# A change to a kernel

A Trainium2 kernel in Tile. Each change is traced through the code before it is run; then its result is given, and at the end why.

## The inputs

From the reference program:

~~~python
D_MODEL = 1024
BATCH = 1
SEQ = 512
DEPTH = 1
HEAD_DIM = D_MODEL // 16
RET_HEADS = 8
NSA_HEADS = 8
NSA_KV_GROUPS = 2
HEADS_PER_GROUP = NSA_HEADS // NSA_KV_GROUPS
RET_WIDTH = RET_HEADS * HEAD_DIM
NSA_WIDTH = NSA_HEADS * HEAD_DIM
MIX_WIDTH = RET_WIDTH + NSA_WIDTH
KV_WIDTH = NSA_KV_GROUPS * HEAD_DIM
RET_CHUNK = 128
RET_ROPE_BASE = 10000.0
NSA_ROPE_BASE = 500000.0
ROPE_DIM = HEAD_DIM // 4
CMP_BLOCK = 32
CMP_STRIDE = 16
CMP_HIDDEN = 256
SLC_BLOCK = 64
SLC_TOPK = 16
WINDOW = 512
NSA_QBLK = 64
NEG = -1e30
BIG = 1e9
EPS = 1e-6
SPLITS = (RET_WIDTH, RET_WIDTH, RET_WIDTH, RET_WIDTH, NSA_WIDTH, 6 * KV_WIDTH, 3 * NSA_HEADS, NSA_WIDTH)
PROJ_WIDTH = sum(SPLITS)
CHUNK = 64
HEAD_DIM_2 = 64
H_SB = 8
H_CH = 8
W_SB = H_SB * HEAD_DIM_2
W_CH = H_CH * HEAD_DIM_2
MIX_WIDTH_2 = W_SB + W_CH
LOOKBACK = 8
BAND = (LOOKBACK + 1) * CHUNK
REL_CLIP = 128
Q_BLOCK = 128
D_FF = 2816
PLE_DIM = 256
NEG_INF = -1e30
_drawn_inputs = setup_inputs
def setup_inputs(seed=0):
    out = dict(first_inputs(seed))
    for name, value in second_inputs(seed + 1).items():
        if name != "x":
            out[name + "_2"] = value
    return out
def setup_inputs(seed=0):
    import zlib
    import numpy as np
    out = dict(_drawn_inputs(seed))
    spreads = {}
    factors = {'g_post': 2.729,
     'cmp_pe_k': 8.0,
     'cmp_w1_k': 2.773,
     'cmp_w2_k': 2.838,
     'cmp_pe_v': 4.865,
     'rel_bias_2': 8.0,
     'g_ffn2_pre_2': 2.855,
     'g_ffn2_post_2': 4.161}
    for name, (base, spread) in spreads.items():
        noise = np.random.default_rng([zlib.crc32(name.encode()), seed]).standard_normal(out[name].shape)
        drawn = base * np.exp(spread * noise) if base else spread * noise
        out[name] = __import__('jax').numpy.asarray(drawn.astype(out[name].dtype))
    for name, factor in factors.items():
        out[name] = (out[name] * factor).astype(out[name].dtype)
    return out
~~~

## The kernel

This version passes the check below. Parts that the changes do not touch are left out, as marked.

~~~python
import math
from contextlib import ExitStack
import numpy as np
import concourse.bass as bass
import concourse.tile as tile
from concourse import mybir
from concourse.bass_utils import run_bass_kernel_spmd as _run
F32 = mybir.dt.float32
F32R = mybir.dt.float32r
I32 = mybir.dt.int32
AF = mybir.ActivationFunctionType
ALU = mybir.AluOpType
AX = mybir.AxisListType
PSUM = bass.MemoryType.PSUM
P = 128
SEQ = 512
D = 1024
NT = SEQ // P
HD = 64
D_FF = 2816
# ... lines 21 to 29 stand in the diff
    if a.shape[1] < 1024:
        a = np.concatenate([a, np.zeros((P, 1024 - a.shape[1]), np.float32)], axis=1)
    return a
def _nsa_perm():
    return np.concatenate([np.arange(h * HD, (h + 1) * HD) for p in range(4) for h in (p, p + 4)])
def weight_items():
    items = []
    def tm(name, src, cols, nks, rows=None):
        k0 = 0
        for i, nk in enumerate(nks):
            def f(inp, k0=k0, nk=nk):
                w = inp[src][0]
                if rows is not None:
                    w = w[rows]
                return _tm(w, cols, k0, nk)
            items.append(((name, i), f))
            k0 += nk
    r = np.arange
    two = [2] * 4
    perm = _nsa_perm()
    for part in (1, 0):
        for h in range(2):
            c0 = part * D + h * 512
# ... lines 53 to 62 stand in the diff
                w = inp[s][0][i * 512:(i + 1) * 512]
                return w.reshape(4, P, 256).transpose(1, 0, 2).reshape(P, 1024)
            items.append((("w1" + which, i), f))
    def f2(inp):
        a = np.stack([inp["cmp_w2_" + s][0].reshape(2, P, HD) for s in "kv"])
# ... lines 68 to 73 stand in the diff
    for i in range(4):
        tm(("rg", i), "w_in", r(1536 + i * P, 1536 + (i + 1) * P), [8])
    for i in range(4):
        tm(("ng", i), "w_in", 3352 + perm[i * P:(i + 1) * P], [8])
    out_rows = np.concatenate([np.arange(512), 512 + perm])
# ... lines 79 to 109 left out
def const_tables():
    a = np.zeros((P, C1_W), np.float32)
# ... lines 112 to 118 stand in the diff
    gq = np.exp(t[:, None] * lg[None, :]) * HD ** -0.5
    gk = np.exp(-t[:, None] * lg[None, :])
    a[:, 896:928] = gq.reshape(NT, P, 8).transpose(1, 0, 2).reshape(P, 32)
# ... lines 122 to 128 stand in the diff
    a[:, 1128] = (i >= 31)
    a[:, 1129] = -0.5
    b = np.zeros((P, C2_W), np.float32)
# ... lines 132 to 138 stand in the diff
    f = lambda s: np.asarray(inp[s])
    host = {k: np.asarray(v) for k, v in inp.items()}
    out = {"wpack": np.stack([fn(host) for _, fn in ITEMS])}
    out["x"] = f("x")[0]
    out["ct"] = np.ascontiguousarray(f("c")[0].reshape(8, P).T)
# ... lines 144 to 155 left out
    rb = f("rel_bias_2")[0]
# ... lines 157 to 164 left out
class Prog:
    def __init__(self, ctx, nc, tc, a, out, dbg=None, stop=None):
        self.nc, self.tc, self.a, self.out = nc, tc, a, out
# ... lines 168 to 174 stand in the diff
        self.split_at = 0
        self.get_at = 0
        self.raw = {}
        self.hl = {}
        self.RA, self.SA = 6, 2
    def name(self, s):
        self.n += 1
        return f"{s}_{self.n}"
    def U(self, shape, dt=F32, s="u"):
        return self.sb.tile(shape, dt, name=self.name(s), tag="u", bufs=N_UNITS)
    def S(self, shape, dt=F32, s="s"):
        return self.sb.tile(shape, dt, name=self.name(s), tag="s", bufs=N_SMALL)
    def T(self, shape, dt=F32, s="t", bufs=12):
        return self.sb.tile(shape, dt, name=self.name(s), tag="t", bufs=bufs)
# ... lines 189 to 196 stand in the diff
            self.nc.sync.dma_start(t, self.a["wpack"][self.dma_at])
            self.raw[self.dma_at] = t
            self.dma_at += 1
# ... lines 200 to 221 left out
    def mm3(self, out, ah, al, bh, bl, start, stop):
        mm = self.nc.tensor.matmul
        mm(out, ah, bh, start=start, stop=False)
        mm(out, ah, bl, start=False, stop=False)
        mm(out, al, bh, start=False, stop=stop)
    def tm_group(self, name, nks, lhs, banks, ncols=512, tail=0, done=None):
        toks = list(range(len(banks)))
        nk_all = sum(nks)
        k = 0
        def one(it, kk, kg, t):
            h, l = it
            ah, al = lhs(kg, t)
            c = slice(kk * ncols, (kk + 1) * ncols)
            self.mm3(banks[t][:, :ncols], ah, al, h[:, c], l[:, c], kg == 0, kg == nk_all - 1)
        n = len(nks)
        for i in range(n - tail):
            it = self.get((name, i))
            for kk in range(nks[i]):
                for t in toks:
                    one(it, kk, k + kk, t)
                    yield
            k += nks[i]
        if tail:
            its = [self.get((name, i)) for i in range(n - tail, n)]
            for t in toks:
                kg = k
                for it, nk in zip(its, nks[n - tail:]):
                    for kk in range(nk):
                        one(it, kk, kg, t)
                        kg += 1
                        yield
                if done:
                    done(t)
        elif done:
            for t in toks:
                done(t)
    def fm_tile(self, name, xh, xl, bank, c0=0, c1=512, it=None):
# ... lines 259 to 261 left out
        mm = self.nc.tensor.matmul
# ... lines 263 to 269 left out
    def bank_transpose(self, src, xh, xl, t):
        nc = self.nc
        for q in range(2):
            b = self.B("tp")
            for j in range(4):
                k = 4 * q + j
                nc.tensor.transpose(b[:, j * P:(j + 1) * P], src[:, k * P:(k + 1) * P], self.ident)
            for u in range(2):
                hv = xh[2 * q + u][:, :, t * P:(t + 1) * P]
                lv = xl[2 * q + u][:, :, t * P:(t + 1) * P]
                bv = b[:, u * 256:(u + 1) * 256].rearrange("p (k c) -> p k c", k=2)
                nc.scalar.activation(hv, bv, AF.Copy)
                nc.vector.tensor_tensor(lv, bv, hv.bitcast(F32), op=ALU.subtract)
    def new_x(self):
        return ([self.U([P, 2, 512], F32R, "xh") for _ in range(4)], [self.U([P, 2, 512], F32R, "xl") for _ in range(4)])
    def row(self, s, off=0):
        t = self.U([P, 1024], F32, "row")
        src = self.a[s]
        self.nc.gpsimd.dma_start(t, bass.AP(tensor=src.tensor, offset=src.offset + off, ap=[[0, P], [1, 1024]]))
        return t
    def rstd(self, ss, n, eps=EPS):
        r = self.T([P, 1])
        self.nc.gpsimd.tensor_scalar(r, ss, 1.0 / n, eps, op0=ALU.mult, op1=ALU.add)
        r2 = self.T([P, 1])
        self.nc.gpsimd.tensor_tensor(r2, r, self.nh, op=ALU.pow)
        return r2
# ... lines 296 to 300 left out
        b.ss = self.T([P, NT, 4], F32, "ss")
        b.fg, b.x, b.xn, b.r = {}, {}, {}, {}
        b.xh = b.xl = None
        return b
    def post_half(self, b, t, h, bank, gate=None):
# ... lines 306 to 309 left out
        junk = self.S([P, 512], F32, "junk")
        nc.scalar.activation(junk, src, AF.Square, accum_out=b.ss[:, t, h:h + 1])
        nc.vector.tensor_tensor(b.fg[t][:, h * 512:(h + 1) * 512], src, b.grow[:, h * 512:(h + 1) * 512], op=ALU.mult)
    def post_stage(self, b, t, stage):
# ... lines 314 to 318 left out
        elif stage == 2:
# ... lines 320 to 328 left out
            junk = b.fg[t]
# ... lines 330 to 350 left out
    def load_x(self, b):
        for t in range(NT):
            b.x[t] = self.U([P, 1024], F32, "xres")
            self.nc.gpsimd.dma_start(b.x[t], b.xsrc(t))
# ... lines 355 to 362 left out
        for _ in group(done):
# ... lines 364 to 370 left out
def run_all(g):
    for _ in g:
        pass
def weave(main, fill, ratio=1.0):
    acc = 0.0
    for n in main:
        acc += ratio * (1 if n is None else n)
        while acc >= 1.0:
            acc -= 1.0
            next(fill, None)
def chain(*gs):
    for g in gs:
        yield from g
def bview(ap, shape):
    return ap.to_broadcast(shape)
class Part1(Prog):
    def load_consts(self):
# ... lines 388 to 395 stand in the diff
        o = C1[key] - P
        return self.k1[:, o:o + w]
    def rope_tables(self):
        nc = self.nc
        pi = self.C([P, 5], I32, "pos")
# ... lines 401 to 444 left out
    def modulation(self, part, cb, epilogue):
        for h in range(2):
            b = self.B("ada")
            yield from self.tm_group(("ada", part, h), [2] * 4, lambda k, t: (self.ch[:, k, :], self.cl[:, k, :]), [b])
            epilogue(h, b)
# ... lines 450 to 462 stand in the diff
        self.ch = self.U([P, 8, P], F32R, "ch")
        self.cl = self.U([P, 8, P], F32R, "cl")
# ... lines 465 to 499 stand in the diff
            hv = dh[u][:, :, t * P:(t + 1) * P]
            lv = dl[u][:, :, t * P:(t + 1) * P]
            bv = b[:, u * 256:(u + 1) * 256].rearrange("p (k c) -> p k c", k=2)
            nc.scalar.activation(hv, bv, AF.Copy)
            nc.vector.tensor_tensor(lv, bv, hv.bitcast(F32), op=ALU.subtract)
    def rot_ret(self, bank, dec, t):
        nc = self.nc
        qs = self.S([P, 8, 2, 32], F32, "qs")
# ... lines 508 to 512 left out
        cs, sn = self.cosd[:, t], self.sind[:, t]
# ... lines 514 to 521 left out
    def rot16(self, qs, n, t, rows=P):
# ... lines 523 to 525 left out
        cs = self.cos16[:rows, t].rearrange("p a c -> p (a c)")
# ... lines 527 to 532 left out
    def two(self, s):
        return [self.U([P, 2, 512], F32R, s) for _ in range(2)]
    def proj_ret(self):
        nc = self.nc
        self.qh, self.ql, self.kh, self.kl = (self.two(s) for s in ("qh", "ql", "kh", "kl"))
        self.rv = [self.U([P, 8, 128], F32R, "rv") for _ in range(NT)]
        decq, deck = self.k1s("decq", 32), self.k1s("deck", 32)
        def rot(banks, dec, dh, dl):
            for t in range(NT):
                r = self.rot_ret(banks[t], dec, t)
                yield
                self.tr4(r, dh, dl, t)
                yield
        def vout(banks):
            for t in range(NT):
# ... lines 548 to 550 left out
                nc.vector.tensor_scalar(m, m, 1.0 / 64, None, op0=ALU.mult)
                vs = self.S([P, 8, 64], F32, "vs")
                nc.vector.tensor_tensor(vs, v3, m[:, :, None].to_broadcast([P, 8, 64]), op=ALU.subtract)
                nc.scalar.activation(self.rv[t][:, :, 0:64], vs, AF.Copy)
                nc.vector.tensor_tensor(self.rv[t][:, :, 64:128], vs, self.rv[t][:, :, 0:64].bitcast(F32), op=ALU.subtract)
# ... lines 556 to 567 stand in the diff
        self.nqh, self.nql = self.two("nqh"), self.two("nql")
        b = [self.B("nq") for _ in range(NT)]
        yield from self.tm_group("nq", [2] * 4, self.lhs_x, b)
# ... lines 571 to 577 stand in the diff
            nq_out(t)
            yield
        self.kTh = self.U([P, 2, 512], F32R, "kTh")
        self.kTl = self.U([P, 2, 512], F32R, "kTl")
        self.vsw = [self.U([P, 2, 2, 2, 128], F32R, "vsw") for _ in range(2)]
        b = [self.B("kvsw") for _ in range(NT)]
        yield from self.tm_group("kvsw", [2] * 4, self.lhs_x, b)
        for t in range(NT):
            v = b[t].rearrange("p (s kv c) -> p s kv c", s=2, kv=2)
            ks = self.S([P, 4, 64], F32, "ks")
            nc.scalar.activation(ks.rearrange("p (s g) c -> p s (g c)", s=2), v[:, :, 0, :], AF.Copy)
            vv = v[:, :, 1, :].rearrange("p s (g c) -> p s g c", g=2)
            vh = self.vsw[t // 2][:, t % 2, :, :, 0:64]
            nc.scalar.activation(vh, vv, AF.Copy)
            nc.vector.tensor_tensor(self.vsw[t // 2][:, t % 2, :, :, 64:128], vv, vh.bitcast(F32), op=ALU.subtract)
# ... lines 593 to 598 stand in the diff
        self.gl = self.C([P, NT, 24], F32, "gl")
        for t in range(NT):
# ... lines 601 to 607 stand in the diff
                for par in range(2):
                    src = tp[g * 64:(g + 1) * 64, 0:256].rearrange("p (kv m two) -> p kv m two", kv=2, two=2)[:, :, :, par]
                    dst = self.K2[par * 64:(par + 1) * 64, :, g, t * 64:(t + 1) * 64]
                    if par == 0:
                        nc.scalar.activation(dst, src, AF.Copy)
# ... lines 613 to 615 left out
    def compress(self):
# ... lines 617 to 620 left out
        for kv in range(2):
# ... lines 622 to 628 left out
            for u in range(2):
                v = Ff[:, u * 8:(u + 1) * 8].rearrange("p m g n -> p m (g n)")
                nc.scalar.activation(fs[u][:, :, 0, :], v, AF.Copy)
                nc.vector.tensor_tensor(fs[u][:, :, 1, :], v, fs[u][:, :, 0, :].bitcast(F32), op=ALU.subtract)
            FS.append(fs)
# ... lines 634 to 640 stand in the diff
                    m = i * 4 + m4
# ... lines 642 to 649 left out
            tmp = self.S([P, 256], F32, "hf")
            hs = self.S([P, 256], F32, "hs")
# ... lines 652 to 658 stand in the diff
            hh = self.S([P, 2, 2, 64], F32R, "hh")
            hl = self.S([P, 2, 2, 64], F32R, "hl")
            for r in range(2):
                nc.scalar.activation(hh[:, :, r, :], tv, AF.Copy)
                nc.vector.tensor_tensor(hl[:, :, r, :], tv, hh[:, :, r, :].bitcast(F32), op=ALU.subtract)
            hid.append((hh, hl))
            yield
# ... lines 666 to 672 stand in the diff
                c = slice(kv * 128 + j * 64, kv * 128 + (j + 1) * 64)
                sel = (lambda z: z[:, j].rearrange("p r n -> p (r n)")[:, 0:M])
                self.mm3(b[0:M, 0:64], sel(hh), sel(hl), wh[:, c], wl[:, c], j == 0, j == 1)
            outs.append(b)
# ... lines 677 to 683 stand in the diff
        nc.gpsimd.memset(self.bdh.bitcast(F32), 0.0)
        nc.gpsimd.memset(self.bdl.bitcast(F32), 0.0)
        for g in range(2):
            r, c = slice(g * 64, g * 64 + 64), slice(g * 32, g * 32 + 32)
            nc.scalar.activation(self.bdh[r, c], tp[0:64, c], AF.Copy)
# ... lines 689 to 693 left out
    def blocks(self, pt):
        H, L, Z = pt
        yield 0, H[:, 0:512], L[:, 0:512]
        yield 1, H[:, 512:896], L[:, 512:896]
        yield 2, Z[:, 0, :], Z[:, 1, :]
        yield 3, H[:, 896:1024], L[:, 896:1024]
    def new_pt(self):
        return (self.U([P, 1024], F32R, "pth"), self.U([P, 1024], F32R, "ptl"), self.S([P, 2, 256], F32R, "ptz"))
    def pt_split(self, pt, piece, src):
        nc = self.nc
        H, L, Z = pt
        h, l = {"X": (H[:, 0:512], L[:, 0:512]), "Y": (H[:, 512:1024], L[:, 512:1024]), "Z": (Z[:, 0, :], Z[:, 1, :])}[piece]
        nc.scalar.activation(h, src, AF.Copy)
        nc.vector.tensor_tensor(l, src, h.bitcast(F32), op=ALU.subtract)
    def av(self, bank, pt, v, start, stop):
        for jb, h, l in self.blocks(pt):
# ... lines 710 to 718 left out
    def qk_t(self, bank, c0, jb, qh, ql, kh, kl, rows, first=True):
# ... lines 720 to 722 left out
        mm = self.nc.tensor.matmul
        skip = not first
        mm(o, kh[rows, kc], qh[rows, q], start=first, stop=False, skip_group_check=skip)
        mm(o, kh[rows, kc], ql[rows, q], start=False, stop=False, skip_group_check=skip)
# ... lines 727 to 733 stand in the diff
            if len(srcs) > 1:
                if i == 0:
                    acc = sq
                else:
                    nc.vector.tensor_tensor(acc, acc, sq, op=ALU.add)
# ... lines 739 to 744 left out
        nc.vector.tensor_scalar(vf, b[:, 0:NT * n], 1.0 / count, eps, op0=ALU.mult, op1=ALU.add)
# ... lines 746 to 752 stand in the diff
                                   v.rearrange("p t n -> p (t n)")[:, :, None].to_broadcast([P, NT * n, w]))
# ... lines 754 to 756 left out
    def retention(self):
# ... lines 758 to 760 left out
        self.o_ret = [self.U([P, 2, 512], F32, "oret") for _ in range(2)]
        pts = {}
        banks = {}
        def scores(h, piece):
# ... lines 765 to 771 stand in the diff
                d = b.rearrange("p (a c) -> p a c", a=4)[:, 0:4:3, :]
                nc.vector.tensor_tensor(d, d, rmask[:, None, :].to_broadcast([P, 2, P]), op=ALU.mult)
                self.pt_split(pts[h], "Y", b)
            else:
                jb = 0 if piece == "X" else 2
                self.qk_t(b, 0, jb, qh, ql, kh, kl, r)
# ... lines 778 to 784 stand in the diff
        rs = {}
        def norm_a(p):
            rs[p] = self.feature_rstd([self.o_ret[p // 2][:, p % 2]], ones64[:, 0:P:64], 2, HD, 1e-5)
# ... lines 788 to 811 left out
    def sm_scores(self, st, it, qh, ql, kh, kl, rows, add):
# ... lines 813 to 819 stand in the diff
        mm(b[:, :n], ql[rows, q], kh[rows, 0:n], start=False, stop=True)
        pr = self.S([P, 512], F32, "pr")
        m = st["m"]
        i0, i1 = b[:, :n], add(it)
        o = pr[:, :n]
        if len(i1.shape) == 3:
# ... lines 826 to 834 stand in the diff
        m, pr, n = st["m"], st["p"][it], (it + 1) * P
        nc.vector.reciprocal(m[:, it, 3:4], m[:, it, 2:3])
        if gate is None:
            nc.vector.tensor_scalar(pr[:, :n], pr[:, :n], m[:, it, 3:4], None, op0=ALU.mult)
        else:
            nc.vector.tensor_scalar(pr[:, :n], pr[:, :n], m[:, it, 3:4], gate(it), op0=ALU.mult, op1=ALU.mult)
    def sm_trans(self, st, piece):
# ... lines 842 to 848 stand in the diff
            bl = [(1, 1), (1, 2), (1, 3), (3, 3)]
        else:
            bl = [(2, 2), (2, 3)]
        for n, (jb, it) in enumerate(bl):
# ... lines 853 to 875 left out
    def cmp_attention(self):
        nc = self.nc
        e = self.S([P, NT * 24], F32, "ge")
        glf = self.gl.rearrange("p t c -> p (t c)")
        nc.scalar.activation(e, glf, AF.Exp, scale=-1.0)
        nc.vector.tensor_scalar(e, e, 1.0, None, op0=ALU.add)
        nc.vector.reciprocal(glf, e)
# ... lines 883 to 891 stand in the diff
                         self.bdh, self.bdl, True, True)
            s = self.S([P, 8, 32], F32, "cs")
            cm = self.k1s("cmask", 128)[:, t * 32:(t + 1) * 32]
# ... lines 895 to 903 stand in the diff
            gv = gates[:, t, :, 0].rearrange("p (g q) -> p q g", g=2)
            nc.vector.tensor_tensor(mv, mv, gv, op=ALU.mult)
            if t == 0:
                nc.vector.tensor_scalar(m[:, :, 2], m[:, :, 2], vis, None, op0=ALU.mult)
            nc.vector.tensor_tensor(s, s, m[:, :, 2:3].to_broadcast([P, 8, 32]), op=ALU.mult)
            sf = s.rearrange("p h n -> p (h n)")
            for u in range(2):
                nc.tensor.transpose(tps[u][:, t * P:(t + 1) * P], sf[:, u * P:(u + 1) * P], self.ident)
            yield
        self.pch = self.U([P, 2, 512], F32R, "pch")
        self.pcl = self.U([P, 2, 512], F32R, "pcl")
        for u in range(2):
            nc.scalar.activation(self.pch[:, u], tps[u], AF.Copy)
            nc.vector.tensor_tensor(self.pcl[:, u], tps[u], self.pch[:, u].bitcast(F32), op=ALU.subtract)
        yield
    def nsa(self):
        nc = self.nc
        self.o_nsa = [self.U([P, 2, 512], F32, "onsa") for _ in range(2)]
        cm = self.k1s("cm", 512)
        banks = {}
        units = []
        for p in range(4):
            for g in range(2):
                rows = slice(g * 64, g * 64 + 64)
# ... lines 928 to 934 stand in the diff
                            nc.tensor.matmul(b, self.vcr[r, :], src[r, p // 2, :], start=i == 0, stop=False)
                    def finish(st, p=p, g=g, s=s):
                        b = banks[p, g]
                        self.av(b, st["pt"], lambda jb: self.vsw[jb // 2][:, jb % 2, s, g, :], False, s == 1)
                        if s == 1:
                            self.fixup(b, self.o_nsa[p // 2][:, p % 2], g)
                    u = dict(qk=(self.nqh[p // 2][:, p % 2], self.nql[p // 2][:, p % 2], self.kTh[:, s], self.kTl[:, s]),
                             rows=rows, add=lambda it: cm[:, 512 - (it + 1) * P:512],
                             gate=lambda it, head=head, s=s: self.gates[:, it, head, 1 + s:2 + s], finish=finish)
                    if s == 0:
                        u["begin"] = begin
                    units.append(u)
        yield from self.sm_pipeline(units)
# ... lines 948 to 956 left out
        it = self.get((("rg", i), 0) if i < 4 else (("ng", i - 4), 0))
        yield from self.fm_tile(None, self.xh, self.xl, b, it=it)
# ... lines 959 to 969 left out
        self.xh, self.xl = self.new_x()
# ... lines 971 to 978 left out
    def out_proj(self, name, n, grow, xsrc, nxt, tail=3, lhs=None):
        b = self.post_begin(grow, xsrc, nxt)
        self.load_x(b)
        banks = [self.B("o0") for _ in range(NT)]
# ... lines 983 to 989 stand in the diff
    def part1(self):
        self.xs = [self.dr.tile([P, 1024], F32, name=f"xs{t}") for t in range(NT)]
        self.startup()
# ... lines 993 to 1007 stand in the diff
# ... lines 1008 to 1010 left out
        grow2 = self.row("g_ffn1_pre_2")
        self.out_proj("wo", 4, self.gpost, lambda t: self.a["x"][t * P:(t + 1) * P, :], dict(save=True, grow=grow2))
class Part2(Part1):
# ... lines 1014 to 1059 left out
    def qk2(self, nm, scale, dh, dl, half_n=False):
        nc = self.nc
        def out(i, b):
            h, l = dh[i // 2][:, i % 2], dl[i // 2][:, i % 2]
            nc.scalar.activation(h, b, AF.Copy, scale=scale)
            nc.vector.scalar_tensor_tensor(l, b, scale, h.bitcast(F32), op0=ALU.mult, op1=ALU.subtract)
        if half_n:
            its = [self.get(((nm, i), 0)) for i in range(4)]
            bs = [self.B(nm) for _ in range(4)]
            for c0 in (0, 256):
                for it, b in zip(its, bs):
                    yield from self.fm_tile(None, self.xh, self.xl, b, c0, c0 + 256, it=it)
            for i in range(4):
                out(i, bs[i])
        else:
            for i in range(4):
                it = self.get(((nm, i), 0))
                b = self.B(nm)
                yield from self.fm_tile(None, self.xh, self.xl, b, it=it)
                out(i, b)
# ... lines 1080 to 1087 left out
    def stick(self):
        nc = self.nc
        mm = nc.tensor.matmul
# ... lines 1091 to 1094 left out
        def zs(h):
            p, r = h // 2, slice(64 * (h % 2), 64 * (h % 2) + 64)
            qh, ql = self.qah[p // 2][:, p % 2], self.qal[p // 2][:, p % 2]
            kh, kl = self.kah[p // 2][:, p % 2], self.kal[p // 2][:, p % 2]
            s = st[h] = {"b": {}, "sp": {}}
            T = self.U([P, 1024], F32, "st")
            TZ = self.S([P, 256], F32, "stz")
            s["t"] = {"X": T[:, 0:512], "Y": T[:, 512:1024], "Z": TZ}
            H, L, Z = self.new_pt()
# ... lines 1104 to 1110 stand in the diff
                    mm(b[:, c0:c0 + P], idr, sneg, start=False, stop=True, skip_group_check=True)
                w = 256 if piece == "Z" else 512
                t = s["t"][piece]
# ... lines 1114 to 1124 left out
        def acc(h):
            s = st[h]
            s["pt"] = self.new_pt()
            for piece in "YZX":
# ... lines 1129 to 1138 left out
                w = 256 if piece == "Z" else 512
                t = s["t"][piece]
                nc.scalar.activation(t, b[:, :w], AF.Exp)
                self.pt_split(s["pt"], piece, t)
# ... lines 1143 to 1149 stand in the diff
        for h in range(9):
            gs = []
            if h < 8:
                gs.append(zs(h))
# ... lines 1154 to 1162 left out
    def band(self):
        nc = self.nc
        self.o_b = [self.U([P, 2, 512], F32, "ob") for _ in range(2)]
        rbf = self.C([P, 8], F32, "rbf")
        nc.gpsimd.dma_start(rbf, self.a["rbf"])
        rb = [self.U([P, 4, 256], F32, "rb") for _ in range(2)]
        bm = self.k2[:, 384:512]
# ... lines 1170 to 1172 left out
        for h in range(8):
            p, rows = h // 2, slice(64 * (h % 2), 64 * (h % 2) + 64)
            bias = {}
# ... lines 1176 to 1187 stand in the diff
                                  self.kbh[p // 2][:, p % 2], self.kbl[p // 2][:, p % 2]),
                              rows=rows, add=lambda it, bias=bias: bias["t"][:, 512 - (it + 1) * P:512],
                              gate=None, begin=begin, finish=finish))
        yield from self.sm_pipeline(units)
# ... lines 1192 to 1201 left out
    def ple(self):
        nc = self.nc
        pt = self.U([P, 2, 512], F32, "pt")
# ... lines 1205 to 1221 left out
        banks = [self.B("pg") for _ in range(NT)]
# ... lines 1223 to 1225 left out
        banks1 = [self.B("pg") for _ in range(NT)]
# ... lines 1227 to 1231 left out
    def part2(self):
# ... lines 1233 to 1238 left out
        run_all(self.qk2("qa", HD ** -0.5, self.qah, self.qal, half_n=True))
        run_all(self.qk2("ka", 1.0, self.kah, self.kal))
        self.va = [self.U([P, 8, 128], F32R, "va") for _ in range(NT)]
        run_all(self.v2("va", self.va))
# ... lines 1243 to 1255 stand in the diff
        gc = self.C([P, 8], F32, "gc")
        nc.gpsimd.dma_start(gc, self.a["gout"])
        mh, ml = self.new_x()
# ... lines 1259 to 1261 left out
        self.xh, self.xl = mh, ml
        if self.stop == "mixed2":
            return
        grow = self.row("g_mix_post_2")
        self.out_proj("wo2", 4, grow, lambda t: self.xs[t], dict(save=True, grow=self.row("g_ffn2_pre_2")))
        self.ffn(2, dict(save=True, grow=None))
        self.ple()
# ... lines 1269 to 1275 stand in the diff
            p.part2()
        if dump:
            dump(p)
def kernel(**inputs):
# ... lines 1280 to 1282 left out
    for name, v in layout(inputs).items():
# ... lines 1284 to 1290 stand in the diff
~~~

## The check

Each version is built for the chip and then run in the instruction-level simulator with its race detector on. The run must end, and the outputs must be finite and agree with the reference within bounds. A version can fail by a data race, a semaphore race, a deadlock, NaN or inf, wrong values, a read of memory that it has not written, or a refusal by the build. The simulator fills memory that was never written with NaN and refuses most reads of bytes that still belong to an earlier tile. Tile gives a tile its slot at its first write; tiles of one tag take their slots in the order in which the code first writes them, while other ready work may be reordered; a deadlock over slots is found when the kernel is built. The race detector takes semaphore waits and drains, with what follows from them, as order. Queue order serves between TensorE's matmuls and transposes, except in the row-tile case below; on another engine it does not order a compute instruction's write after an earlier compute instruction's read, whatever the distance. It also counts as data races, when nothing orders them, two engines on one PSUM bank and 32-partition quadrant, reads included; two matmuls from different row tiles of one tiling mode into one bank and quadrant; and two Pool instructions in which different Q7 cores both read or both write the same 16 partitions, the cores being counted from each operand's start partition. A wait on an engine's compute instruction covers its earlier compute instructions. Most reads of SBUF or PSUM bytes last written under another tensor's name are refused, padding included.

## Change 1, to the kernel above

~~~diff
--- before.py
+++ after.py
@@ -21,9 +21,11 @@
 NF = D_FF // P
 NC_CMP = 31
 NEG = -1e30
+BIG = 1e30
 EPS = 1e-6
 N_UNITS = 46
 N_SMALL = 8
+W_RET, W_CMP, W_NSA, W_STICK = 3.0, 6.0, 0.8, 1.5
 def _tm(w, cols, k0, nk):
     a = w[k0 * P:(k0 + nk) * P, cols]
     a = a.reshape(nk, P, a.shape[1]).transpose(1, 0, 2).reshape(P, -1)
@@ -53,10 +55,8 @@
             tm(("ada", part, h), "w_ada", r(c0, c0 + 512), two)
     tm("rq", "w_in", r(0, 512), two)
     tm("rk", "w_in", r(512, 1024), two)
+    tm("kvg", "w_in", np.concatenate([r(2560, 2816), r(3328, 3352)]), [3, 3, 2])
     tm("rv", "w_in", r(1024, 1536), two)
-    tm("nq", "w_in", 2048 + perm, two)
-    tm("kvsw", "w_in", r(2560 + 256, 2560 + 768), two)
-    tm("kvg", "w_in", np.concatenate([r(2560, 2816), r(3328, 3352)]), [3, 3, 2])
     for which in ("k", "v"):
         for i in range(4):
             def f(inp, i=i, s="cmp_w1_" + which):
@@ -68,6 +68,8 @@
         a = a.transpose(2, 0, 1, 3).reshape(P, 256)
         return np.concatenate([a, np.zeros((P, 768), np.float32)], axis=1)
     items.append((("w2", 0), f2))
+    tm("nq", "w_in", 2048 + perm, two)
+    tm("kvsw", "w_in", r(2560 + 256, 2560 + 768), two)
     for h in range(2):
         c0 = 2 * D + h * 512
         tm(("ada", 2, h), "w_ada", r(c0, c0 + 512), two)
@@ -112,7 +114,7 @@
     i = np.arange(P)
     a[:, 0:128] = np.eye(P)
     a[:, 128:256] = (i[:, None] <= i[None, :])
-    a[:, 256 + 384:768] = np.where(i[None, :] <= i[:, None], 0.0, NEG)
+    a[:, 256 + 384:768] = np.where(i[None, :] <= i[:, None], 0.0, BIG)
     a[:, 768:896] = (i[:, None] // 64 == i[None, :] // 64)
     lg = np.log1p(-np.power(2.0, -5.0 - np.arange(8)))
     t = np.arange(SEQ)
@@ -122,7 +124,7 @@
     a[:, 928:960] = gk.reshape(NT, P, 8).transpose(1, 0, 2).reshape(P, 32)
     n = np.arange(32)
     ok = (16 * n[None, :] + 31 <= t[:, None]) & (n[None, :] < NC_CMP)
-    a[:, 960:1088] = np.where(ok, 0.0, NEG).reshape(NT, P, 32).transpose(1, 0, 2).reshape(P, 128)
+    a[:, 960:1088] = np.where(ok, 0.0, BIG).reshape(NT, P, 32).transpose(1, 0, 2).reshape(P, 128)
     f = np.float32
     a[:, 1088:1120] = np.power(f(10000.0), -(np.arange(32, dtype=f) / f(32)))[None]
     a[:, 1120:1128] = np.power(f(500000.0), -(np.arange(8, dtype=f) / f(8)))[None]
@@ -132,7 +134,7 @@
     b[:, 0:128] = np.where(i[:, None] < i[None, :], 0.0, NEG)
     b[:, 128:256] = np.where(i[:, None] >= i[None, :], -1.0, 0.0)
     b[:, 256:384] = -1.0
-    b[:, 384:512] = np.where((i[:, None] // 64 >= i[None, :] // 64), 0.0, NEG)
+    b[:, 384:512] = np.where((i[:, None] // 64 >= i[None, :] // 64), 0.0, BIG)
     b[:, 512:640] = 1.0
     return a, b
 def layout(inp):
@@ -168,7 +170,7 @@
         self.dbg = dbg or {}
         self.stop = stop
         self.sb = ctx.enter_context(tc.tile_pool(name="sb", bufs=1))
-        self.ps = ctx.enter_context(tc.tile_pool(name="ps", bufs=8, space=PSUM))
+        self.ps = ctx.enter_context(tc.tile_pool(name="ps", bufs=4, space=PSUM))
         self.dr = ctx.enter_context(tc.tile_pool(name="dr", bufs=1, space=bass.MemoryType.DRAM))
         self.n = 0
         self.dma_at = 0
@@ -189,8 +191,8 @@
     def C(self, shape, dt=F32, s="c"):
         n = self.name(s)
         return self.sb.tile(shape, dt, name=n, tag=n, bufs=1)
-    def B(self, s="b"):
-        return self.ps.tile([P, 512], F32, name=self.name(s), tag="ps")
+    def B(self, s="b", tag="mm"):
+        return self.ps.tile([P, 512], F32, name=self.name(s), tag=tag)
     def dma_to(self, i):
         while self.dma_at < min(i, len(ITEMS)):
             t = self.U([P, 1024], F32, "raw")
@@ -388,8 +390,6 @@
         nc, a = self.nc, self.a
         self.ident = self.C([P, P], F32, "ident")
         nc.scalar.dma_start(self.ident, a["k1"][:, 0:P])
-        self.nh = self.C([P, 1], F32, "nh")
-        nc.gpsimd.memset(self.nh, -0.5)
         self.k1 = self.U([P, 1008], F32, "k1")
         nc.scalar.dma_start(self.k1, a["k1"][:, P:C1_W])
     def k1s(self, key, w):
@@ -450,13 +450,8 @@
     def startup(self):
         nc, a = self.nc, self.a
         ct = self.C([P, 8], F32, "ct")
-        nc.scalar.dma_start(ct, a["ct"])
-        self.load_consts()
-        xt = []
-        for t in range(NT):
-            xt.append(self.U([P, 1024], F32, "x0"))
-            nc.scalar.dma_start(xt[t], a["x"][t * P:(t + 1) * P, :])
-        b_sc, gp, b_sh = self.row("b_ada", 1024), self.row("g_pre"), self.row("b_ada", 0)
+        nc.sync.dma_start(ct, a["ct"])
+        self.dma_to(8)
         cs = self.C([P, 8], F32, "cs")
         nc.scalar.preload_act_table_set("silu_and_others")
         nc.scalar.activation(cs, ct, AF.Silu)
@@ -465,35 +460,44 @@
         cbc = cs[:, :, None].to_broadcast([P, 8, P])
         nc.scalar.activation(self.ch, cbc, AF.Copy)
         nc.vector.tensor_tensor(self.cl, cbc, self.ch.bitcast(F32), op=ALU.subtract)
+        b_sc, gp = self.row("b_ada", 1024), self.row("g_pre")
         ss = self.T([P, NT])
-        r = []
-        self.dma_to(4)
-        for t in range(NT):
-            junk = self.U([P, 1024], F32, "junk")
-            nc.scalar.activation(junk, xt[t], AF.Square, accum_out=ss[:, t:t + 1])
-            r.append(self.rstd(ss[:, t:t + 1], D))
-        self.rope_tables()
+        r, xt = [], []
+        self.nh = self.C([P, 1], F32, "nh")
+        nc.gpsimd.memset(self.nh, -0.5)
+        def load_x():
+            for t in range(NT):
+                xt.append(self.U([P, 1024], F32, "x0"))
+                nc.sync.dma_start(xt[t], a["x"][t * P:(t + 1) * P, :])
+                junk = self.U([P, 1024], F32, "junk")
+                nc.scalar.activation(junk, xt[t], AF.Square, accum_out=ss[:, t:t + 1])
+                r.append(self.rstd(ss[:, t:t + 1], D))
         def ep_scale(h, bank):
             c = slice(h * 512, (h + 1) * 512)
             nc.vector.tensor_tensor(b_sc[:, c], bank, b_sc[:, c], op=ALU.add)
             nc.vector.scalar_tensor_tensor(gp[:, c], b_sc[:, c], 1.0, gp[:, c], op0=ALU.add, op1=ALU.mult)
+            if h == 0:
+                load_x()
             for t in range(NT):
                 nc.vector.scalar_tensor_tensor(xt[t][:, c], xt[t][:, c], r[t], gp[:, c], op0=ALU.mult, op1=ALU.mult)
+        run_all(self.modulation(1, None, ep_scale))
+        b_sh = self.row("b_ada", 0)
+        self.load_consts()
+        self.rope_tables()
+        self.xh, self.xl = self.new_x()
         def ep_shift(h, bank):
             c = slice(h * 512, (h + 1) * 512)
             nc.vector.tensor_tensor(b_sh[:, c], bank, b_sh[:, c], op=ALU.add)
-        run_all(self.modulation(1, None, ep_scale))
+            for t in range(NT):
+                nc.vector.tensor_tensor(xt[t][:, c], xt[t][:, c], b_sh[:, c], op=ALU.add)
+                self.tr4(xt[t][:, c], self.xh[2 * h:2 * h + 2], self.xl[2 * h:2 * h + 2], t)
         run_all(self.modulation(0, None, ep_shift))
-        self.xh, self.xl = self.new_x()
-        for t in range(NT):
-            nc.vector.tensor_tensor(xt[t], xt[t], b_sh, op=ALU.add)
-            self.bank_transpose(xt[t], self.xh, self.xl, t)
     def lhs_x(self, k, t):
         c = slice(t * P, (t + 1) * P)
         return self.xh[k // 2][:, k % 2, c], self.xl[k // 2][:, k % 2, c]
     def tr4(self, src, dh, dl, t, n=4):
         nc = self.nc
-        b = self.B("tp")
+        b = self.B("tp", "at")
         for j in range(n):
             nc.tensor.transpose(b[:, j * P:(j + 1) * P], src[:, j * P:(j + 1) * P], self.ident)
         for u in range(n // 2):
@@ -556,12 +560,13 @@
                 yield
         bq = [self.B("rq") for _ in range(NT)]
         run_all(self.tm_group("rq", [2] * 4, self.lhs_x, bq, tail=3))
-        bk = [self.B("rk") for _ in range(NT)]
+        bk = [self.B("rk", "at") for _ in range(NT)]
         weave(rot(bq, decq, self.qh, self.ql), g := self.tm_group("rk", [2] * 4, self.lhs_x, bk), 4.0)
         run_all(g)
+        weave(rot(bk, deck, self.kh, self.kl), g := self.proj_kvg(), 3.0)
+        run_all(g)
         bv = [self.B("rv") for _ in range(NT)]
-        weave(rot(bk, deck, self.kh, self.kl), g := self.tm_group("rv", [2] * 4, self.lhs_x, bv), 4.0)
-        run_all(g)
+        run_all(self.tm_group("rv", [2] * 4, self.lhs_x, bv))
         run_all(vout(bv))
     def proj_nsa(self):
         nc = self.nc
@@ -571,7 +576,7 @@
         b2 = []
         def nq_out(t):
             qs = self.S([P, 8, 64], F32, "nqs")
-            nc.scalar.activation(qs, b[t].rearrange("p (h c) -> p h c", h=8), AF.Copy, scale=HD ** -0.5)
+            nc.scalar.activation(qs, b[t].rearrange("p (h c) -> p h c", h=8), AF.Copy, scale=-HD ** -0.5)
             self.rot16(qs, 8, t)
             self.tr4(qs.rearrange("p h c -> p (h c)"), self.nqh, self.nql, t)
         for t in range(NT):
@@ -593,6 +598,8 @@
             self.rot16(ks, 4, t)
             self.tr4(ks.rearrange("p h c -> p (h c)"), [self.kTh], [self.kTl], t, n=2)
             yield
+    def proj_kvg(self):
+        nc = self.nc
         b = [self.B("kvg") for _ in range(NT)]
         yield from self.tm_group("kvg", [3, 3, 2], self.lhs_x, b, ncols=280)
         self.K2 = self.U([P, 2, 2, 256], F32, "K2")
@@ -601,7 +608,7 @@
             ks = self.S([P, 256], F32, "kcs")
             nc.scalar.activation(ks, b[t][:, 0:256], AF.Copy)
             nc.vector.tensor_copy(self.gl[:, t, :], b[t][:, 256:280])
-            tp = self.B("tp")
+            tp = self.B("tp", "at")
             for j in range(2):
                 nc.tensor.transpose(tp[:, j * P:(j + 1) * P], ks[:, j * P:(j + 1) * P], self.ident)
             for g in range(2):
@@ -634,7 +641,7 @@
             yield
         hid = []
         for kv, nm in enumerate("kv"):
-            b = self.B("hid")
+            b = self.B("hid", "at")
             for i in range(4):
                 h, l = self.get(("w1" + nm, i))
                 for m4 in range(4):
@@ -652,7 +659,7 @@
             nc.scalar.activation(tmp[0:64, :], b[64:128, 0:256], AF.Copy)
             nc.vector.tensor_tensor(hs[0:64, :], b[0:64, 0:256], tmp[0:64, :], op=ALU.add)
             nc.scalar.activation(hs[0:64, :], hs[0:64, :], AF.Silu)
-            tp = self.B("tp")
+            tp = self.B("tp", "at")
             for j in range(2):
                 nc.tensor.transpose(tp[:, j * 64:(j + 1) * 64], hs[0:64, j * P:(j + 1) * P], self.ident[0:64, 0:64])
             tv = tp[:, 0:128].rearrange("p (j n) -> p j n", j=2)
@@ -666,7 +673,7 @@
         wh, wl = self.get(("w2", 0))
         outs = []
         for kv in range(2):
-            b = self.B("w2")
+            b = self.B("w2", "at")
             hh, hl = hid[kv]
             M = 64 if kv == 0 else 128
             for j in range(2):
@@ -677,7 +684,7 @@
         kcs = self.S([P, 1, 64], F32, "kcs")
         nc.scalar.activation(kcs[0:64, 0, :], outs[0][0:64, 0:64], AF.Copy)
         self.rot16(kcs[0:64], 1, 4, rows=64)
-        tp = self.B("tp")
+        tp = self.B("tp", "at")
         nc.tensor.transpose(tp[0:64, 0:64], kcs[0:64, 0, :], self.ident[0:64, 0:64])
         self.bdh = self.C([P, 64], F32R, "bdh")
         self.bdl = self.C([P, 64], F32R, "bdl")
@@ -727,7 +734,7 @@
         mm(o, kl[rows, kc], qh[rows, q], start=False, stop=True, skip_group_check=skip)
     def feature_rstd(self, srcs, sel, n, count, eps):
         nc = self.nc
-        b = self.B("var")
+        b = self.B("var", "at")
         for i, o in enumerate(srcs):
             sq = self.S([P, 512], F32, "sq")
             nc.scalar.activation(sq, o, AF.Square)
@@ -746,7 +753,7 @@
         nc.gpsimd.tensor_tensor(vf, vf, self.nh.to_broadcast([P, NT * n]), op=ALU.pow)
         return v
     def spread(self, v, n):
-        b = self.B("sp")
+        b = self.B("sp", "at")
         w = P // n
         rep = self.S([P, 512], F32, "rep")
         self.nc.vector.tensor_copy(rep.rearrange("p (a w) -> p a w", w=w),
@@ -765,7 +772,7 @@
             p, r = h // 2, slice(64 * (h % 2), 64 * (h % 2) + 64)
             qh, ql = self.qh[p // 2][:, p % 2], self.ql[p // 2][:, p % 2]
             kh, kl = self.kh[p // 2][:, p % 2], self.kl[p // 2][:, p % 2]
-            b = self.B("rs")
+            b = self.B("rs", "at")
             if piece == "Y":
                 self.qk_t(b, 0, 1, qh, ql, kh, kl, r)
                 self.qk_t(b, 384, 3, qh, ql, kh, kl, r)
@@ -778,7 +785,7 @@
                 nc.vector.tensor_tensor(b[:, 0:P], b[:, 0:P], rmask, op=ALU.mult)
                 self.pt_split(pts[h], piece, b[:, 0:512 - jb * P])
         def out(h):
-            banks[h] = self.B("ro")
+            banks[h] = self.B("ro", "at")
             self.av(banks[h], pts.pop(h), lambda jb: self.rv[jb][:, h, :], True, True)
             o = self.o_ret[h // 4][:, (h // 2) % 2]
             self.fixup(banks.pop(h), o, h % 2)
@@ -813,7 +820,7 @@
         nc = self.nc
         n = (it + 1) * P
         q = slice(it * P, (it + 1) * P)
-        b = self.B("sc")
+        b = self.B("sc", "at")
         mm = nc.tensor.matmul
         mm(b[:, :n], qh[rows, q], kh[rows, 0:n], start=True, stop=False)
         mm(b[:, :n], qh[rows, q], kl[rows, 0:n], start=False, stop=False)
@@ -826,9 +833,8 @@
             a = i1.shape[1]
             i0 = i0.rearrange("p (a c) -> p a c", a=a)
             o = o.rearrange("p (a c) -> p a c", a=a)
-        nc.vector.tensor_tensor_reduce(o, i0, i1, 1.0, NEG, op0=ALU.add, op1=ALU.max, accum_out=m[:, it, 0:1])
-        nc.vector.tensor_scalar(m[:, it, 1:2], m[:, it, 0:1], -1.0, None, op0=ALU.mult)
-        nc.scalar.activation(pr[:, :n], pr[:, :n], AF.Exp, bias=m[:, it, 1:2], accum_out=m[:, it, 2:3])
+        nc.vector.tensor_tensor_reduce(o, i0, i1, 1.0, BIG, op0=ALU.add, op1=ALU.min, accum_out=m[:, it, 0:1])
+        nc.scalar.activation(pr[:, :n], pr[:, :n], AF.Exp, bias=m[:, it, 0:1], scale=-1.0, accum_out=m[:, it, 2:3])
         st["p"][it] = pr
     def sm_scale(self, st, it, gate):
         nc = self.nc
@@ -842,7 +848,7 @@
         nc = self.nc
         if "pt" not in st:
             st["pt"] = self.new_pt()
-        b = self.B("tp")
+        b = self.B("tp", "at")
         if piece == "X":
             bl = [(0, it) for it in range(4)]
         elif piece == "Y":
@@ -883,9 +889,9 @@
         gates = self.gl.rearrange("p t (h b) -> p t h b", b=3)
         self.gates = gates
         vis = self.k1s("vis", 1)
-        tps = [self.B("ct") for _ in range(2)]
+        tps = [self.B("ct", "at") for _ in range(2)]
         for t in range(NT):
-            b = self.B("cs")
+            b = self.B("cs", "at")
             for p in range(4):
                 q = slice(t * P, (t + 1) * P)
                 self.mm3(b[:, p * 64:(p + 1) * 64], self.nqh[p // 2][:, p % 2, q], self.nql[p // 2][:, p % 2, q],
@@ -895,9 +901,9 @@
             nc.vector.tensor_tensor(s, b[:, 0:256].rearrange("p (h n) -> p h n", h=8),
                                     cm[:, None, :].to_broadcast([P, 8, 32]), op=ALU.add)
             m = self.T([P, 8, 3], F32, "cm")
-            nc.vector.tensor_reduce(m[:, :, 0], s, axis=AX.X, op=ALU.max)
+            nc.vector.tensor_reduce(m[:, :, 0], s, axis=AX.X, op=ALU.min)
             nc.vector.tensor_tensor(s, s, m[:, :, 0:1].to_broadcast([P, 8, 32]), op=ALU.subtract)
-            nc.scalar.activation(s, s, AF.Exp)
+            nc.scalar.activation(s, s, AF.Exp, scale=-1.0)
             nc.vector.tensor_reduce(m[:, :, 1], s, axis=AX.X, op=ALU.add)
             nc.vector.reciprocal(m[:, :, 2], m[:, :, 1])
             mv = m[:, :, 2].rearrange("p (q g) -> p q g", g=2)
@@ -928,7 +934,7 @@
                 head = p + 4 * g
                 for s in range(2):
                     def begin(p=p, g=g):
-                        b = banks[p, g] = self.B("no")
+                        b = banks[p, g] = self.B("no", "at")
                         rr = (p % 2) * 64 + g * 32
                         r = slice(rr, rr + 32)
                         for i, src in enumerate((self.pch, self.pcl)):
@@ -983,7 +989,7 @@
         run_all(self.tm_group((name, 0), [2] * n, lhs or self.lhs_x, banks))
         for t in range(NT):
             self.post_half(b, t, 0, banks[t])
-        banks1 = [self.B("o1") for _ in range(NT)]
+        banks1 = [self.B("o1", "at") for _ in range(NT)]
         xh, xl = self.boundary(b, lambda done: self.tm_group((name, 1), [2] * n, lhs or self.lhs_x, banks1, tail=tail,
                                                              done=lambda t: done(t, banks1[t])))
         self.xh, self.xl = xh, xl
@@ -993,15 +999,14 @@
         if self.stop == "startup":
             return
         self.proj_ret()
-        f = self.proj_nsa()
-        weave(self.retention(), f, 3.0)
+        f = chain(self.compress(), self.proj_nsa())
+        weave(self.retention(), f, W_RET)
         run_all(f)
         if self.stop == "ret":
             return
-        run_all(self.compress())
         f = self.proj_gates()
-        weave(self.cmp_attention(), f, 6.0)
-        weave(self.nsa(), f, 0.8)
+        weave(self.cmp_attention(), f, W_CMP)
+        weave(self.nsa(), f, W_NSA)
         run_all(f)
         if self.stop == "nsa":
             return
@@ -1104,7 +1109,7 @@
             s["sph"] = {"X": H[:, 0:512], "Y": H[:, 512:1024], "Z": Z[:, 0, :]}
             s["spl"] = {"X": L[:, 0:512], "Y": L[:, 512:1024], "Z": Z[:, 1, :]}
             for piece in "YZX":
-                b = s["b"][piece] = self.B("z")
+                b = s["b"][piece] = self.B("z", "at")
                 for jb in ((1, 3) if piece == "Y" else ((2,) if piece == "Z" else (0,))):
                     c0 = pos[jb][1]
                     self.qk_t(b, c0, jb, qh, ql, kh, kl, r, first=c0 == 0)
@@ -1143,7 +1148,7 @@
                 yield
         def out(h):
             s = st.pop(h)
-            b = self.B("ao")
+            b = self.B("ao", "at")
             self.av(b, s["pt"], lambda jb: self.va[jb][:, h, :], True, True)
             self.fixup(b, self.o_a[h // 4][:, (h // 2) % 2], h % 2)
             yield
@@ -1176,12 +1181,12 @@
             def begin(h=h, bias=bias):
                 bt = self.S([P, 512], F32, "bias")
                 nc.gpsimd.memset(bt[:, 0:256], 0.0)
-                nc.vector.tensor_scalar(bt[:, 256:384], rb[h // 4][:, h % 4, 0:128], rbf[:, h:h + 1], None, op0=ALU.subtract)
-                nc.vector.scalar_tensor_tensor(bt[:, 384:512], rb[h // 4][:, h % 4, 128:256], rbf[:, h:h + 1], bm,
-                                               op0=ALU.subtract, op1=ALU.add)
+                nc.vector.tensor_scalar(bt[:, 256:512], rb[h // 4][:, h % 4, :], rbf[:, h:h + 1], -1.0,
+                                        op0=ALU.subtract, op1=ALU.mult)
+                nc.gpsimd.tensor_tensor(bt[:, 384:512], bt[:, 384:512], bm, op=ALU.add)
                 bias["t"] = bt
             def finish(st, h=h):
-                b = self.B("bo")
+                b = self.B("bo", "at")
                 self.av(b, st["pt"], lambda jb: self.vb[jb][:, h, :], True, True)
                 self.fixup(b, self.o_b[h // 4][:, (h // 2) % 2], h % 2)
             units.append(dict(qk=(self.qbh[p // 2][:, p % 2], self.qbl[p // 2][:, p % 2],
@@ -1243,13 +1248,13 @@
         nc.scalar.preload_act_table_set("natural_log_exp_and_others")
         def fill():
             self.qbh, self.qbl = self.two("qbh"), self.two("qbl")
-            yield from self.qk2("qb", HD ** -0.5, self.qbh, self.qbl)
+            yield from self.qk2("qb", -HD ** -0.5, self.qbh, self.qbl)
             self.kbh, self.kbl = self.two("kbh"), self.two("kbl")
             yield from self.qk2("kb", 1.0, self.kbh, self.kbl)
             self.vb = [self.U([P, 8, 128], F32R, "vb") for _ in range(NT)]
             yield from self.v2("vb", self.vb)
         f = fill()
-        weave(self.stick(), f, 1.5)
+        weave(self.stick(), f, W_STICK)
         run_all(f)
         if self.stop == "stick":
             return
@@ -1269,7 +1274,6 @@
         assert self.get_at == len(ITEMS)
 def program(nc, tc, a, out, stop=None, dump=None):
     with ExitStack() as ctx:
-        ctx.enter_context(tc.manual_schedule())
         p = Part2(ctx, nc, tc, a, out, stop=stop)
         p.part1()
         if stop not in ("startup", "ret", "nsa", "mixed1", "wo"):
@@ -1284,7 +1288,7 @@
         arrays[f"in_{name}_dram"] = v
         a[name] = nc.dram_tensor(f"in_{name}_dram", v.shape, mybir.dt.from_np(v.dtype), kind="ExternalInput").ap()
     out = nc.dram_tensor("out_0_dram", (SEQ, D), F32, kind="ExternalOutput").ap()
-    with tile.TileContext(nc) as tc:
+    with tile.TileContext(nc, schedule_with_timeline_sim=True) as tc:
         program(nc, tc, a, out)
     r = _run(nc, [arrays], core_ids=[0])
     return r.results[0]["out_0_dram"].reshape(1, SEQ, D)
~~~

### Trace

**Step 1. Hunks in order.**
- Constants: `BIG = 1e30`, four weave ratios.
- `weight_items`: `kvg` moves before `rv`; `nq` and `kvsw` move after `w2`.
- Tables: causal, compressed and band masks turn from NEG to BIG.
- PSUM pool: `bufs=8` becomes `bufs=4`; `B` takes a tag, `"mm"` by default or `"at"`.
- `load_consts`/`startup`: `nh` moves, x loads inside `ep_scale`, the shift and transposes go inside `ep_shift`.
- `tr4` takes an `"at"` bank.
- `proj_ret`: `bk` takes `"at"`; `kvg` is woven with the k rotation, and `rv` runs last.
- `nq_out`: scale negated. `proj_kvg` is split from `proj_nsa`.
- `compress`, `feature_rstd`, `spread`, retention, softmax, nsa, stick, band: banks tagged `"at"`.
- `sm_scores`, `cmp_attention`: min in place of max, Exp with `scale=-1.0`.
- `out_proj`: `banks1` in `"at"`.
- `part1`: compress chained with `proj_nsa` under retention.
- Band bias: negated, with a Pool add. `qb` negated.
- `manual_schedule` removed; `schedule_with_timeline_sim=True`.

**Step 2. Item order.** Does the order of `get` still follow ITEMS? `proj_ret` consumes rq, rk, kvg, rv. The chain then runs compress (w1k, w1v, w2) and `proj_nsa` (nq, kvsw). The list reads rq, rk, kvg, rv, w1k, w1v, w2, nq, kvsw. They agree.

**Step 3. Signs.** With q negated, the bank holds -s. Adding BIG at masked places and taking min gives m = -max(s). `exp(-1.0*x + m)` is exp(s - max), and a masked column gives exp(-1e30) = 0. In `cmp_attention`, `subtract` the min and then `scale=-1.0` gives the same. A fully masked row has every x equal to 1e30, so exp is 1, and `vis` zeroes it as `m[:, :, 2]` is multiplied. In the band, `(rb - rbf) * -1.0` covers columns 256 to 511, and `bm` (0 or BIG) is added to 384 to 511. The Pool operands are all in SBUF. The stick table keeps NEG, and `qa` keeps its sign. Column `m[:, it, 1:2]` is no longer written, and its printed reader is gone too. Signs are consistent.

**Step 4. Startup.** Who writes `ident` before `tr4`? `load_consts()` stands after modulation(1), which makes no transposes in the printed code, and before modulation(0), whose `ep_shift` calls `tr4`. `nh` is memset before `load_x` calls `rstd`. `ep_scale(0)` fills `xt` and `r` before the loop that indexes them. For h = 1, `self.xh[2:4]` receives columns 512 to 1023, the placement `bank_transpose` used with q = 1. Sound.

**Step 5. PSUM size.** Two tags of 4 slots, one bank each, make 8 banks, the whole of PSUM as the Trainium skill's PSUM page gives it. The space fits. What remains is whether any span of code needs more than 4 tiles of one tag at once.

**Step 6. `"at"` in `proj_ret`, first weave.** `bq` holds four `"mm"` banks, complete. Then:

`bk = [self.B("rk", "at") for _ in range(NT)]`
`weave(rot(bq, decq, self.qh, self.ql), g := self.tm_group("rk", [2] * 4, self.lhs_x, bk), 4.0)`

- Main step 1: `rot_ret(bq[0])`, then a yield. acc = 4, so four fill steps run: item rk0, kk = 0, t = 0, 1, 2, 3. These are the first writes of bk[0] to bk[3]. All four `"at"` slots are now taken.
- Main step 2: `tr4(r, qh, ql, 0)` makes `b = self.B("tp", "at")`, a fifth `"at"` tile. Its first transpose must wait for a `bk` bank.
- The reader of a `bk` bank is `rot(bk, deck, ...)` in the next weave. It needs the whole rk group: four items, 8 k steps.

Program order is therefore impossible here. Can reordering save it, with the rk matmuls and `rot_ret(bk[0])` running ahead of the transpose?

**Step 7. What the run-ahead needs.** The matmuls of rk need each item's h and l tiles. The lines of `get` are left out. The printed `self.RA, self.SA = 6, 2` suggests raw loads up to six items ahead and splits two ahead, with `raw` tiles in tag `"u"`, as `dma_to` shows; the split tiles are presumably units too.

The tiles `qh` and `ql` come from `self.U` in `two`, tag `"u"`. Their first write is the evacuation inside `tr4` for t = 0. In code order:
- rk0 is got at the first fill step. With a look-ahead of two, splits reach rk2 at most.
- `tr4` t = 0 first-writes `qh[0]`, `ql[0]`, `qh[1]`, `ql[1]`.
- Four more fill steps finish rk0 (kk = 1).
- `rot_ret(bq[1])`, then fill step 9 calls `get(("rk", 1))`, which on that reading first-writes the split tiles of rk3.

So the rk3 split tiles follow `qh` in tag `"u"`, and tiles of one tag are first written in code order, however many of the 46 slots are free.

The cycle: `qh`'s first write waits for the transpose into `tp`; `tp` waits for a slot held by `bk`; `bk[0]` waits for its reader, which waits for the last rk matmul; that matmul waits for rk3's split tiles; those wait for the first write of `qh`. No instruction in it can be moved ahead. A look-ahead of three or more splits would avoid this `"u"` link, and the printed value is 2.

**Step 8. The small tag.** Even without the unit link, the rotated tiles of bq[0] to bq[3] would stay live in the 8 `"s"` slots until their transposes, while `rot_ret(bk[0])` needs its own `qs`. Four held plus temporaries may fit; the temporaries are in left-out lines. This adds a second, uncertain obstacle.

**Step 9. Remaining places.**
- Stick: zs(h) makes three `"at"` banks while acc(h-1) apparently still holds three. `nc.scalar.activation(t, b[:, :w], AF.Exp)` writes an existing tile, so Y of h-1 can release its bank without new slots; no cycle shows.
- `out_proj`: `banks` is read by `post_half` before `banks1` is written, and `bank_transpose` uses `"mm"`. It fits.
- `cmp_attention`: two `tps` and one `cs` at a time, three or four with overlap. It fits.
- `ple`: `banks` and `banks1` are both `"mm"`, and the lines between are left out.
- Races: dependencies are tracked per tile, and no printed line opens an unordered pair.

**Step 10. Weighing.** The arithmetic is consistent and no unwritten read shows. The fault met first is in `proj_ret`: four `rk` accumulators fill `"at"` before the first `tp` of the same tag, and the code-order rule on `"u"` closes the loop through `qh`. It would be found when the kernel is built. The doubt lies in the left-out `get`. The forecast is a deadlock over slots.

Verdict before the run: it deadlocks (chance of passing: 17 in 100).

### Result

The version deadlocked.

~~~text
DeadlockException: Deadlock detected!
Tile tp_154_651 (needed by I-652, InstMatmult from kernel.py::502) is waiting for a slot of tag 'at' of pool 'ps' (bufs=4); all of that tag's slots are held by rk_144_621, rk_145_622, rk_146_623, rk_147_624.
If the tiles on a line above must be live at the same time, raise bufs= for their tag or give some of them another tag.
  line 1291, in kernel: with tile.TileContext(nc, schedule_with_timeline_sim=True) as tc:
~~~

## Trying a fix

Steps 6 and 7 found this fault: `tp_154_651`, wanted by transpose I-652, waits on tag `at` (bufs=4), held by `rk_144_621` to `rk_147_624`. Only that weave's `tr4` must move, to `"mm"`, where each `rot_ret` releases a `bq` bank; the k rotation keeps `"at"`.

~~~diff
--- before.py
+++ after.py
@@ -496,7 +496,7 @@
         c = slice(t * P, (t + 1) * P)
         return self.xh[k // 2][:, k % 2, c], self.xl[k // 2][:, k % 2, c]
-    def tr4(self, src, dh, dl, t, n=4):
-        nc = self.nc
-        b = self.B("tp", "at")
+    def tr4(self, src, dh, dl, t, n=4, tag="at"):
+        nc = self.nc
+        b = self.B("tp", tag)
         for j in range(n):
             nc.tensor.transpose(b[:, j * P:(j + 1) * P], src[:, j * P:(j + 1) * P], self.ident)
@@ -542,9 +542,9 @@
         self.rv = [self.U([P, 8, 128], F32R, "rv") for _ in range(NT)]
         decq, deck = self.k1s("decq", 32), self.k1s("deck", 32)
-        def rot(banks, dec, dh, dl):
+        def rot(banks, dec, dh, dl, tag="at"):
             for t in range(NT):
                 r = self.rot_ret(banks[t], dec, t)
                 yield
-                self.tr4(r, dh, dl, t)
+                self.tr4(r, dh, dl, t, tag=tag)
                 yield
         def vout(banks):
@@ -562,5 +562,5 @@
         run_all(self.tm_group("rq", [2] * 4, self.lhs_x, bq, tail=3))
         bk = [self.B("rk", "at") for _ in range(NT)]
-        weave(rot(bq, decq, self.qh, self.ql), g := self.tm_group("rk", [2] * 4, self.lhs_x, bk), 4.0)
+        weave(rot(bq, decq, self.qh, self.ql, "mm"), g := self.tm_group("rk", [2] * 4, self.lhs_x, bk), 4.0)
         run_all(g)
         weave(rot(bk, deck, self.kh, self.kl), g := self.proj_kvg(), 3.0)
~~~

In code order `rot_ret(bq[0])` comes before the first `tp`, so that tile takes a released `"mm"` slot while `bk` fills `"at"`. The earlier version had the same nine tiles over eight banks. The k rotation reuses `bk` banks beside four `kvg` banks. Later risks are the eight `"s"` slots when `compress` joins `retention`, the three `z` banks per head in `stick`, and left-out `"mm"` users; together they make passing roughly even. Chance of passing: 50 in 100.

The patched version passed the check.

The pass confirms that the build now finds slots through the q rotation, and no second fault shows; the version was not run on a chip. The patch cures the fault and gives up the split for the q transposes alone, which share `"mm"` with `bq` and stand ahead of `kvg` there. "Only that weave's `tr4` must move" is too strong: one tag of eight served before the change. That `rot_ret` frees its bank early rests partly on left-out lines.

## Why change 1 failed

A tile that needs a slot of a full tag waits until a holder has had its last access; when, for every holder, that access itself depends on the waiting tile, or on work that cannot run ahead of it, no order exists. The message shows the full tag and its holders; what stops the run-ahead is likely the same-tag order in SBUF. Before the change one tag of eight protected these lines, since a `bq` bank already read could serve the transpose.

On a chip. The build stops while the instructions are being ordered, so no program exists and nothing reaches a chip.

The trace in hindsight. The forecast was right, and step 6 decided it; its count holds: a ratio of 4.0 gives four fill steps per yield, and `rk` has 8 k steps over four items. Step 5's total of eight banks holds too: the space was enough and the division by tag was not.

Steps 7 and 8 rest on left-out lines: the body of `get`, the meaning of `self.RA, self.SA = 6, 2`, and the temporaries of `rot_ret`. "No instruction in it can be moved ahead" therefore stays likely; the message confirms the slot holders, not the link through `qh`. Step 9 left `stick` and `ple` in some doubt. The patched version leaves their lines as the change has them and passes, so neither deadlocks there.

To carry over. When a change splits one tag into smaller ones, run the woven generators by hand and count the tiles of each tag that are live: a group holding every slot until a later loop leaves none for a scratch tile of that tag in between, unless the work up to the last access of one tile of the group can run ahead of the scratch tile.
